# Hybrid encoder layer: neighbourhood attention, gated linear recurrence, merge, layer norm

A Trainium2 kernel in Tile, and a series of changes to it. Each change is traced through the code, then its result is given.

The kernel normalises 1024 tokens in eight 128-token tiles and projects them with matmuls whose operands are split into high and low float32r parts, some through a seven-product block scheme. Intermediate results go to DRAM scratch tensors and are loaded again by later phases. Attention runs per head: `score_unit` fills `probs` for the next head while `head_pv` transposes the current head's probabilities and accumulates them against `vv` in two PSUM banks, with matmuls of the recurrent branch issued between as filler. The recurrence uses gate matmuls, activation functions and a scan on the Vector engine; both branches are then merged, projected and normalised. The Tensor engine keeps the order of the code, as the Vector engine does in `layer_norm_last`, and other ordering comes from tracked tile dependencies and from the slots of each tag, with eight PSUM banks under the tag `bank`.

## The reference

~~~python
import math
import jax, jax.numpy as jnp
from jax import lax
import numpy as np
D_MODEL = 1024
BATCH = 1
SEQ = 1024
DEPTH = 1
GRID_W = 64
N_HEADS_A = 8
HEAD_DIM = 64
W_ATTN = N_HEADS_A * HEAD_DIM
WIN_H = 8
WIN_W = 16
N_BLOCKS_B = 8
BLOCK_W = 64
W_LRU = N_BLOCKS_B * BLOCK_W
CONV_W = 4
C_LRU = 8.0
SPLITS = (W_ATTN, W_ATTN, W_ATTN, W_ATTN, W_LRU, W_LRU, D_MODEL, D_MODEL)
D_IN = sum(SPLITS)
ALPHA = (2 * DEPTH) ** 0.25
BETA = (8 * DEPTH) ** -0.25
LN_EPS = 1e-5
kernel_name = "hybrid_natten_rglru_deepnorm_encoder"
def layer_norm(x, g, b):
    xf = x.astype(jnp.float32)
    mu = jnp.mean(xf, axis=-1, keepdims=True)
    var = jnp.mean(jnp.square(xf - mu), axis=-1, keepdims=True)
    y = (xf - mu) * lax.rsqrt(var + LN_EPS)
    return (y * g.astype(jnp.float32) + b.astype(jnp.float32)).astype(x.dtype)
def neighbourhood_attention(q, k, v, rpb):
    B, S, H, Dh = q.shape
    rows = S // GRID_W
    kh = min(WIN_H, rows)
    r = jnp.arange(rows)
    c = jnp.arange(GRID_W)
    rs = jnp.clip(r - kh // 2, 0, rows - kh)
    cs = jnp.clip(c - WIN_W // 2, 0, GRID_W - WIN_W)
    key_r = rs[:, None] + jnp.arange(kh)[None, :]
    key_c = cs[:, None] + jnp.arange(WIN_W)[None, :]
    dr = key_r - r[:, None] + (WIN_H - 1)
    dc = key_c - c[:, None] + (WIN_W - 1)
    n_keys = kh * WIN_W
    scale = Dh ** -0.5
    q_rows = (q * scale).reshape(B, rows, GRID_W, H, Dh).transpose(1, 0, 2, 3, 4)
    def row_fn(args):
        q_row, kr, drr = args
        idx = (kr[None, :, None] * GRID_W + key_c[:, None, :]).reshape(GRID_W, n_keys)
        k_g = k[:, idx]
        v_g = v[:, idx]
        bias = rpb[:, drr[:, None, None], dc[None, :, :]]
        bias = bias.transpose(0, 2, 1, 3).reshape(H, GRID_W, n_keys).astype(jnp.float32)
        s = jnp.einsum('bqhd,bqnhd->bhqn', q_row, k_g).astype(jnp.float32) + bias[None]
        p = jax.nn.softmax(s, axis=-1).astype(v.dtype)
        return jnp.einsum('bhqn,bqnhd->bqhd', p, v_g)
    o = lax.map(row_fn, (q_rows, key_r, dr))
    return o.transpose(1, 0, 2, 3, 4).reshape(B, S, H * Dh)
def centred_depthwise_conv(u, w, b):
    S = u.shape[1]
    left = CONV_W // 2
    up = jnp.pad(u, ((0, 0), (left, CONV_W - 1 - left), (0, 0)))
    out = sum(up[:, j:j + S] * w[j] for j in range(CONV_W))
    return out + b
def _lin_combine(e1, e2):
    a1, b1 = e1
    a2, b2 = e2
    return a1 * a2, a2 * b1 + b2
def rg_lru(x, w_gate, b_gate, lam, reverse):
    B, S, W = x.shape
    xb = x.reshape(B, S, N_BLOCKS_B, BLOCK_W)
    g = jnp.einsum('bsnd,gnde->gbsne', xb, w_gate) + b_gate[:, None, None]
    g = jax.nn.sigmoid(g.astype(jnp.float32)).reshape(2, B, S, W)
    r_gate, i_gate = g[0], g[1]
    log_a = -C_LRU * jax.nn.softplus(-lam.astype(jnp.float32)) * r_gate
    a = jnp.exp(log_a)
    mult = jnp.sqrt(-jnp.expm1(2.0 * log_a))
    first = S - 1 if reverse else 0
    pos = jnp.arange(S)[None, :, None]
    mult = jnp.where(pos == first, 1.0, mult)
    bx = mult * i_gate * x.astype(jnp.float32)
    _, h = lax.associative_scan(_lin_combine, (a, bx), axis=1, reverse=reverse)
    return h.astype(x.dtype)
def hybrid_layer(x, w_in, rpb, conv_w, conv_b, gate_w, gate_b, lam, w_ba, w_bb, b_merge, w_out, ln_g, ln_b):
    B, S, D = x.shape
    proj = x @ w_in
    offs = list(np.cumsum(SPLITS)[:-1])
    q, k, v, z_a, u, z_b, g_a, g_b = jnp.split(proj, offs, axis=-1)
    hs = (B, S, N_HEADS_A, HEAD_DIM)
    attn = neighbourhood_attention(q.reshape(hs), k.reshape(hs), v.reshape(hs), rpb)
    y_a = attn * jax.nn.silu(z_a)
    u = centred_depthwise_conv(u, conv_w, conv_b)
    h = rg_lru(u, gate_w[0], gate_b[0], lam[0], False) + rg_lru(u, gate_w[1], gate_b[1], lam[1], True)
    y_b = h * jax.nn.silu(z_b)
    m = jax.nn.sigmoid(g_a + b_merge[0]) * (y_a @ w_ba) + jax.nn.sigmoid(g_b + b_merge[1]) * (y_b @ w_bb)
    out = m @ w_out
    return layer_norm(ALPHA * x + out, ln_g, ln_b)
def setup_inputs(seed: int = 0) -> dict:
    key = jax.random.key(seed)
    ks = jax.random.split(key, 16)
    f32 = jnp.float32
    D = D_MODEL
    x = jax.random.normal(ks[0], (BATCH, SEQ, D), f32)
    emb_ln_g = 1.0 + 0.01 * jax.random.normal(ks[1], (D,), f32)
    emb_ln_b = 0.01 * jax.random.normal(ks[2], (D,), f32)
    w_in = jax.random.normal(ks[3], (DEPTH, D, D_IN), f32) * D ** -0.5
    rpb = 0.1 * jax.random.normal(ks[4], (DEPTH, N_HEADS_A, 2 * WIN_H - 1, 2 * WIN_W - 1), f32)
    conv_w = jax.random.normal(ks[5], (DEPTH, CONV_W, W_LRU), f32) * CONV_W ** -0.5
    conv_b = 0.01 * jax.random.normal(ks[6], (DEPTH, W_LRU), f32)
    lru_gate_w = jax.random.normal(ks[7], (DEPTH, 2, 2, N_BLOCKS_B, BLOCK_W, BLOCK_W), f32) * BLOCK_W ** -0.5
    lru_gate_b = 0.01 * jax.random.normal(ks[8], (DEPTH, 2, 2, N_BLOCKS_B, BLOCK_W), f32)
    a_c = jax.random.uniform(ks[9], (DEPTH, 2, W_LRU), f32, 0.9, 0.999)
    a_base = a_c ** (1.0 / C_LRU)
    lru_lambda = jnp.log(a_base) - jnp.log1p(-a_base)
    w_branch_attn = jax.random.normal(ks[10], (DEPTH, W_ATTN, D), f32) * (W_ATTN ** -0.5) * BETA
    w_branch_lru = jax.random.normal(ks[11], (DEPTH, W_LRU, D), f32) * (W_LRU ** -0.5) * BETA
    b_merge = 0.01 * jax.random.normal(ks[12], (DEPTH, 2, D), f32)
    w_out = jax.random.normal(ks[13], (DEPTH, D, D), f32) * (D ** -0.5) * BETA
    ln_g = 1.0 + 0.01 * jax.random.normal(ks[14], (DEPTH, D), f32)
    ln_b = 0.01 * jax.random.normal(ks[15], (DEPTH, D), f32)
    return {"x": x, "emb_ln_g": emb_ln_g, "emb_ln_b": emb_ln_b, "w_in": w_in, "rpb": rpb,
            "conv_w": conv_w, "conv_b": conv_b, "lru_gate_w": lru_gate_w, "lru_gate_b": lru_gate_b,
            "lru_lambda": lru_lambda, "w_branch_attn": w_branch_attn, "w_branch_lru": w_branch_lru,
            "b_merge": b_merge, "w_out": w_out, "ln_g": ln_g, "ln_b": ln_b}
def reference(x, emb_ln_g, emb_ln_b, w_in, rpb, conv_w, conv_b, lru_gate_w, lru_gate_b, lru_lambda,
              w_branch_attn, w_branch_lru, b_merge, w_out, ln_g, ln_b):
    h = layer_norm(x, emb_ln_g, emb_ln_b)
    for l in range(DEPTH):
        h = hybrid_layer(h, w_in[l], rpb[l], conv_w[l], conv_b[l], lru_gate_w[l], lru_gate_b[l],
                         lru_lambda[l], w_branch_attn[l], w_branch_lru[l], b_merge[l], w_out[l],
                         ln_g[l], ln_b[l])
    return h
_drawn_inputs = setup_inputs
def setup_inputs(seed=0):
    import zlib
    import numpy as np
    out = dict(_drawn_inputs(seed))
    spreads = {}
    factors = {'emb_ln_g': 5.257,
     'emb_ln_b': 4.091,
     'rpb': 8.0,
     'conv_b': 5.943,
     'lru_gate_b': 64.0,
     'w_branch_attn': 3.997,
     'b_merge': 35.963,
     'ln_g': 33.115,
     'ln_b': 32.956}
    for name, (base, spread) in spreads.items():
        noise = np.random.default_rng([zlib.crc32(name.encode()), seed]).standard_normal(out[name].shape)
        drawn = base * np.exp(spread * noise) if base else spread * noise
        out[name] = __import__('jax').numpy.asarray(drawn.astype(out[name].dtype))
    for name, factor in factors.items():
        out[name] = (out[name] * factor).astype(out[name].dtype)
    return out
~~~

## The kernel

This version passes the check below.

~~~python
import math
from contextlib import ExitStack
import concourse.bass as bass
import concourse.tile as tile
from concourse import mybir
from concourse._compat import with_exitstack
from concourse.masks import make_identity
F32 = mybir.dt.float32
F32R = mybir.dt.float32r
AF = mybir.ActivationFunctionType
ALU = mybir.AluOpType
P = 128
S = 1024
D = 1024
NK = D // P
H = 8
DH = 64
GR, GC = 16, 64
NT = S // P
HALF = 512
ALPHA = 2.0 ** 0.25
EPS = 1e-5
C_LRU = 8.0
N_PAIR = 14
LEAD, QKP, POOLED = 2, 6, 4
LATE = 11
BLOCKS = (1, 6, 0, 2, 3, 4, 5, 7)
SCORES = (0, 1, 2, 5, 6, 7, 3, 4)
PV_LAG = 3
FILL = (1, 4, 7)
POOL_T = (1, 3, 4, 6)
PRE = (0, 6)
WARM = 70
LRU_SLOTS = [(0, 0, 'c'), (1, 0, 0), (2, 0, 1), (2, 1, 'c'), (3, 1, 0), (4, 1, 1), (5, 2, 'c'), (6, 2, 0), (7, 2, 1), (7, 3, 'c'), (9, 3, 0), (10, 3, 1)]
BIAS_W = 7 * P
SM_CW, SM_CB, SM_GB, SM_LAM, SM_BM, SM_N = 0, 16, 20, 36, 44, 60
TILES = [(slice(0, GR), slice(8 * i, 8 * i + 8)) for i in range(NT)]
def near(t):
    return range(max(t - 1, 0), min(t + 2, NT))
def tiled(ap, n):
    return ap[:, n * HALF:(n + 1) * HALF].rearrange("p (j r c) -> p j r c", r=GR, c=8)
def gridded(ap, n):
    return ap.rearrange("p (r j c) -> p j r c", r=GR, c=8)[:, 4 * n:4 * n + 4]
@with_exitstack
def encoder_kernel(ctx, tc, x, gb, w_qk, w_v, w_s, w_ba, w_bb, w_gate, smalls, bias, w_out, out):
    nc = tc.nc
    V, A, G, PE, SP = nc.vector, nc.scalar, nc.gpsimd, nc.tensor, nc.sync
    def pool(name, side="left", **kw):
        return tc.alloc_tile_pool(name=name, bufs=1, side=side, reuse_waits="tile", **kw)
    ps = tc.alloc_tile_pool(name="ps", bufs=8, space=bass.MemoryType.PSUM)
    dram = tc.alloc_tile_pool(name="dram", bufs=1, space=bass.MemoryType.DRAM)
    cst = pool("cst")
    hb = pool("hb")
    hb12 = pool("hb12", "right")
    def bank(name):
        return ps.tile([P, HALF], F32, tag="bank", name=name)
    h_d = dram.tile([NT, P, D], F32, name="h_d")
    v_d = dram.tile([NT, P, H, 2 * DH], F32, name="v_d")
    q_d = dram.tile([4, 2, 2, DH, S], F32, name="q_d")
    k_d = dram.tile([4, 2, P, S], F32, name="k_d")
    za_d = dram.tile([4, P, S], F32, name="za_d")
    zb_d = dram.tile([4, P, S], F32, name="zb_d")
    yb_d = dram.tile([4, P, S], F32, name="yb_d")
    ga_d = dram.tile([NK, P, S], F32, name="ga_d")
    gb_d = dram.tile([NK, P, S], F32, name="gb_d")
    ident = cst.tile([P, P], F32, name="ident")
    make_identity(nc, ident[:])
    eps_t = cst.tile([P, 1], F32, name="eps_t")
    V.memset(eps_t[:], EPS)
    warm = cst.tile([P, 1], F32, name="warm")
    A.activation(warm[:], eps_t[:], AF.Sqrt)
    sm = cst.tile([P, SM_N], F32, name="sm")
    def pair(pl, shape, name, **kw):
        return [pl.tile(shape, F32R, name=f"{name}_{c}", **({**kw, "tag": kw["tag"] + c} if "tag" in kw else kw))
                for c in "hl"]
    B11 = pair(hb, [P, 4, HALF], "b11")
    B21 = pair(hb, [P, 4, HALF], "b21")
    B22 = pair(hb, [P, 4, HALF], "b22")
    B12 = pair(hb12, [P, 4, HALF], "b12")
    blocks = [[B11, B12], [B21, B22]]
    def lo_of(eng, lo, full, hi):
        eng.tensor_tensor(lo, full, hi.bitcast(F32), ALU.subtract)
    def mm3(o, ops, quantum=None, late=False):
        prods = [[(lh, rh), (ll, rh), (lh, rl)] for (lh, ll), (rh, rl) in ops]
        if late:
            prods = [[p[:2] for p in prods], [p[2:] for p in prods]]
            prods = prods[0] + prods[1]
        prods = [p for q in prods for p in q]
        for i, (a, b) in enumerate(prods):
            PE.matmul(o, a, b, start=(i == 0), stop=(i == len(prods) - 1))
            if quantum and i % quantum == quantum - 1:
                yield
    def run(gen):
        for _ in gen:
            pass
    wpl = pool("wpl", "right")
    def plain_w(src, nk, name):
        st = wpl.tile([P, nk, P], F32, tag="ws", bufs=2, name=name + "_s")
        hi, lo = pair(wpl, [P, nk, P], name, tag="w", bufs=2)
        SP.dma_start(st[:], src)
        A.copy(hi[:], st[:])
        lo_of(G, lo[:], st[:], hi[:])
        return hi, lo
    qk_w = {}
    def qk_prep(m):
        if m < 8:
            qk_w[m] = plain_w(w_qk[m], NK, f"wqk{m}")
    ln = pool("ln")
    wv = pair(ln, [P, NK, HALF], "wv")
    gb_t = ln.tile([P, 2, D], F32, name="gb_t")
    def layer_norm(pl, z, g, b, o, name, tmp, pooled=False, parts=1, chunks=2, done=None):
        st = pl.tile([P, 4, 6], F32, tag="st", bufs=3, name=name + "st")
        mv = pl.tile([P, 2], F32, tag="mv", bufs=3, name=name + "mv")
        sd = pl.tile([P, 1], F32, tag="sd", bufs=3, name=name + "sd")
        ve = pl.tile([P, 2], F32, tag="ve", bufs=3, name=name + "ve")
        for c in range(chunks):
            V.bn_stats(st[:, c, :], z[:, c * D // chunks:(c + 1) * D // chunks])
        V.bn_aggr(mv[:], st[:, :chunks, :])
        A.activation(sd[:], mv[:, 1:2], AF.Sqrt, bias=eps_t[:])
        V.tensor_scalar(ve[:, 0:1], mv[:, 1:2], EPS, None, ALU.add)
        V.reciprocal(sd[:], sd[:])
        V.scalar_tensor_tensor(ve[:, 1:2], sd[:], sd[:], ve[:, 0:1], ALU.mult, ALU.mult)
        V.tensor_scalar(ve[:, 1:2], ve[:, 1:2], -0.5, 1.5, ALU.mult, ALU.add)
        V.tensor_tensor(sd[:], sd[:], ve[:, 1:2], ALU.mult)
        if pooled:
            V.tensor_scalar(tmp, z, mv[:, 0:1], sd[:], ALU.subtract, ALU.mult)
            G.tensor_tensor(tmp, tmp, g, ALU.mult)
            G.tensor_tensor(o, tmp, b, ALU.add)
        else:
            for c in range(parts):
                sl = slice(c * D // parts, (c + 1) * D // parts)
                V.scalar_tensor_tensor(tmp[:, sl], z[:, sl], mv[:, 0:1], g[:, sl], ALU.subtract, ALU.mult)
                V.scalar_tensor_tensor(o[:, sl], tmp[:, sl], sd[:], b[:, sl], ALU.mult, ALU.add)
                if done is not None:
                    done(sl)
    def layer_norm_last(pl, z, gb, r, dst):
        st = pl.tile([P, 4, 6], F32, name="last_st")
        mv = pl.tile([P, 2], F32, name="last_mv")
        sd, v1, v2 = (pl.tile([P, 1], F32, name=f"last_{c}") for c in range(3))
        for c in range(4):
            V.bn_stats(st[:, c, :], z[:, c * 256:(c + 1) * 256])
        V.bn_aggr(mv[:], st[:])
        A.activation(sd[:], mv[:, 1:2], AF.Sqrt, bias=eps_t[:])
        steps = [lambda: V.tensor_scalar(v1[:], mv[:, 1:2], EPS, None, ALU.add),
                 lambda: V.reciprocal(sd[:], sd[:]),
                 lambda: V.scalar_tensor_tensor(v2[:], sd[:], sd[:], v1[:], ALU.mult, ALU.mult),
                 lambda: V.tensor_scalar(v2[:], v2[:], -0.5, 1.5, ALU.mult, ALU.add)]
        cuts = [(c * 256, (c + 1) * 256) for c in range(4)]
        for (a, b), f in zip(cuts, steps):
            f()
            V.scalar_tensor_tensor(z[:, a:b], z[:, a:b], mv[:, 0:1], gb[:, 0, a:b], ALU.subtract, ALU.mult)
        V.tensor_tensor(sd[:], sd[:], v2[:], ALU.mult)
        for a, b in cuts:
            V.scalar_tensor_tensor(r[:, a:b], z[:, a:b], sd[:], gb[:, 1, a:b], ALU.mult, ALU.add)
            SP.dma_start(dst[:, a:b], r[:, a:b])
    xs = {}
    def load_x(i):
        xs[i] = ln.tile([P, D], F32, tag="x", bufs=3, name=f"x{i}")
        if i == 0:
            for c in range(2):
                SP.dma_start(xs[i][:, c * HALF:(c + 1) * HALF], x[i][:, c * HALF:(c + 1) * HALF])
        else:
            SP.dma_start(xs[i][:], x[i])
    def load_wv(c):
        sl = slice(2 * c, 2 * c + 2)
        st = ln.tile([P, 2, HALF], F32, tag="wvs", bufs=4, name=f"wvs{c}")
        SP.dma_start(st[:], w_v[:, sl, :])
        A.copy(wv[0][:, sl, :], st[:])
        lo_of(V if c == 3 else G, wv[1][:, sl, :], st[:], wv[0][:, sl, :])
    zero = ln.tile([P, P], mybir.dt.bfloat16, name="zero")
    G.memset(zero[:], 0.0)
    clock = bank("clock")
    for _ in range(WARM):
        PE.matmul(clock[:, :P], zero[:], zero[:], start=True, stop=True)
    load_x(0)
    for c in range(2):
        SP.dma_start(gb_t[:, c, :], gb[c:c + 1, :].partition_broadcast(P))
    load_wv(0)
    load_x(1)
    for c in range(1, 4):
        load_wv(c)
    SP.dma_start(sm[:], smalls)
    def ln_stage(i):
        if i + 2 < NT:
            load_x(i + 2)
        h = ln.tile([P, D], F32, tag="h", bufs=2, name=f"h{i}")
        layer_norm(ln, xs[i][:], gb_t[:, 0, :], gb_t[:, 1, :], h[:], f"ln{i}", xs[i][:], pooled=i >= POOLED, parts=2 if i < 2 else 1)
        SP.dma_start(h_d[i], h[:])
        ti = slice((i % 4) * P, (i % 4 + 1) * P)
        for kk in range(2):
            tp = bank(f"tp{i}_{kk}")
            for k4 in range(4):
                k = 4 * kk + k4
                PE.transpose(tp[:, k4 * P:(k4 + 1) * P], h[:, k * P:(k + 1) * P], ident[:])
            src = tp[:].rearrange("p (k t) -> p k t", k=4)
            hi, lo = blocks[kk][i // 4]
            A.copy(hi[:, :, ti], src)
            lo_of(V, lo[:, :, ti], src, hi[:, :, ti])
    def v_stage(i):
        ti = slice((i % 4) * P, (i % 4 + 1) * P)
        o = bank(f"v{i}")
        yield from mm3(o[:], [([t[:, k, ti] for t in blocks[kk][i // 4]], [t[:, 4 * kk + k, :] for t in wv])
                              for kk in range(2) for k in range(4)], quantum=12, late=i == 0)
        yield
        vs = ln.tile([P, H, 2, DH], F32R, tag="vs", bufs=2, name=f"vs{i}")
        src = o[:].rearrange("p (h d) -> p h d", d=DH)
        A.copy(vs[:, :, 0, :], src)
        lo_of(V, vs[:, :, 1, :], src, vs[:, :, 0, :])
        SP.dma_start(v_d[i], vs[:].rearrange("p h z d -> p h (z d)").bitcast(F32))
    ln_stage(0)
    for i in range(NT):
        v = v_stage(i)
        next(v)
        if i < LEAD:
            next(v)
            next(v)
        if i + 1 < NT:
            ln_stage(i + 1)
        run(v)
        if i == QKP:
            qk_prep(0)
    ln.release()
    qkp = pool("qkp", "right")
    ht = pool("ht")
    T1 = pair(ht, [P, 4, HALF], "t1")
    T2 = pair(ht, [P, 4, HALF], "t2")
    T3 = pair(ht, [P, 4, HALF], "t3")
    T4 = pair(ht, [P, 4, HALF], "t4")
    def t_stage(k):
        def f(t):
            return t[:, k, :].bitcast(F32)
        t1, t2, tt, tu = (qkp.tile([P, HALF], F32, tag=f"tt{c}", name=f"tt{c}_{k}") for c in range(4))
        V.tensor_tensor(t1[:], f(B12[0]), f(B11[0]), ALU.subtract)
        V.tensor_tensor(tt[:], f(B12[1]), f(B11[1]), ALU.subtract)
        V.tensor_tensor(t1[:], t1[:], tt[:], ALU.add)
        V.tensor_tensor(t2[:], f(B22[0]), t1[:], ALU.subtract)
        V.tensor_tensor(t2[:], t2[:], f(B22[1]), ALU.add)
        V.tensor_tensor(tt[:], f(B22[0]), f(B12[0]), ALU.subtract)
        V.tensor_tensor(tu[:], f(B22[1]), f(B12[1]), ALU.subtract)
        V.tensor_tensor(tt[:], tt[:], tu[:], ALU.add)
        V.tensor_tensor(tu[:], f(B21[0]), t2[:], ALU.subtract)
        V.tensor_tensor(tu[:], tu[:], f(B21[1]), ALU.add)
        for t, (hi, lo) in ((t1, T1), (t2, T2), (tt, T3), (tu, T4)):
            A.copy(hi[:, k, :], t[:])
            lo_of(G, lo[:, k, :], t[:], hi[:, k, :])
    wsp = pool("wsp")
    OPS = ("a11", "a12", "s4", "s2", "s1", "s3", "a22")
    s_w = {}
    def s_prep(p):
        if p >= N_PAIR:
            return
        st = [wsp.tile([P, 2, 4, P], F32, tag=f"a{c}", name=f"a{p}_{c}") for c in range(2)]
        for c in range(2):
            SP.dma_start(st[c][:], w_s[p, c])
        a11, a21, a12, a22 = st[0][:, 0], st[0][:, 1], st[1][:, 0], st[1][:, 1]
        s = [wsp.tile([P, 4, P], F32, tag=f"s{c}", name=f"s{p}_{c}") for c in range(4)]
        w = {o: pair(wsp, [P, 4, P], f"w{o}_{p}", tag="w" + o) for o in OPS}
        V.tensor_tensor(s[0][:], a21, a22, ALU.add)
        V.tensor_tensor(s[1][:], s[0][:], a11, ALU.subtract)
        V.tensor_tensor(s[2][:], a11, a21, ALU.subtract)
        V.tensor_tensor(s[3][:], a12, s[1][:], ALU.subtract)
        full = dict(a11=a11, a12=a12, a22=a22, s1=s[0][:], s2=s[1][:], s3=s[2][:], s4=s[3][:])
        for o in OPS:
            V.tensor_copy(w[o][0][:], full[o])
            lo_of(G, w[o][1][:], full[o], w[o][0][:])
        s_w[p] = w
    def s_run(p, consume):
        w = s_w.pop(p)
        def product(a, b):
            o = bank(f"{a}_{p}")
            run(mm3(o[:], [([t[:, k, :] for t in w[a]], [t[:, k, :] for t in b]) for k in range(4)]))
            return o
        u1, u2, u3, u4 = (ev.tile([P, HALF], F32, tag=f"u{c}", name=f"u{c}_{p}") for c in range(1, 5))
        A.copy(u1[:], product("a11", B11)[:])
        consume(0, 0, u1, product("a12", B21))
        o3 = product("s4", B22)
        V.tensor_tensor(u2[:], u1[:], product("s2", T2)[:], ALU.add)
        o = product("s1", T1)
        V.tensor_tensor(u4[:], u2[:], o[:], ALU.add)
        consume(0, 1, u4, o3)
        V.tensor_tensor(u3[:], u2[:], product("s3", T3)[:], ALU.add)
        consume(1, 1, u3, o)
        consume(1, 0, u3, product("a22", T4))
    for m in range(8):
        qk_prep(m + 1)
        if m == 7:
            s_prep(0)
        hi, lo = (qkp.tile([P, S], F32R, tag="qk" + c, bufs=2, name=f"qk{c}{m}") for c in "hl")
        for n in range(2):
            o = bank(f"qk{m}_{n}")
            run(mm3(o[:], [([t[:, 4 * kk + k, :] for t in qk_w[m]], [t[:, k, :] for t in blocks[kk][n]])
                           for kk in range(2) for k in range(4)]))
            sl = slice(n * HALF, (n + 1) * HALF)
            if m < 4:
                A.activation(hi[:, sl], o[:], AF.Copy, scale=0.125)
                V.scalar_tensor_tensor(lo[:, sl], o[:], 0.125, hi[:, sl].bitcast(F32), ALU.mult, ALU.subtract)
            else:
                A.copy(hi[:, sl], o[:])
                lo_of(V, lo[:, sl], o[:], hi[:, sl])
        for z, t in enumerate((hi, lo)):
            if m < 4:
                SP.dma_start(q_d[m, :, z], t[:].bitcast(F32))
            else:
                SP.dma_start(k_d[m - 4, z], t[:].bitcast(F32))
        if m % 2 == 0:
            t_stage(m // 2)
    qkp.release()
    wpl.release()
    hb12.release()
    ev = pool("ev")
    lru = pool("lru", "right")
    sp = lru.tile([P, 8], F32, name="sp")
    nsp = lru.tile([P, 8], F32, name="nsp")
    t0, t1, t2 = (lru.tile([P, 8], F32, name=f"sp{c}") for c in range(3))
    lam = sm[:, SM_LAM:SM_LAM + 8]
    V.tensor_scalar(t0[:], lam, -1.0, None, ALU.mult)
    V.tensor_tensor(t0[:], lam, t0[:], ALU.min)
    A.activation(t0[:], t0[:], AF.Exp)
    V.tensor_scalar(t1[:], t0[:], 2.0, None, ALU.add)
    V.reciprocal(t1[:], t1[:])
    V.tensor_tensor(t0[:], t0[:], t1[:], ALU.mult)
    V.tensor_tensor(t1[:], t0[:], t0[:], ALU.mult)
    V.tensor_scalar(t2[:], t1[:], 1.0 / 21.0, 1.0 / 19.0, ALU.mult, ALU.add)
    for n in (17, 15, 13, 11, 9, 7, 5, 3, 1):
        V.tensor_tensor(t2[:], t2[:], t1[:], ALU.mult)
        V.tensor_scalar(t2[:], t2[:], 1.0 / n, None, ALU.add)
    V.tensor_tensor(t2[:], t2[:], t0[:], ALU.mult)
    V.tensor_scalar(t0[:], lam, -1.0, 0.0, ALU.mult, ALU.max)
    V.scalar_tensor_tensor(t0[:], t2[:], 2.0, t0[:], ALU.mult, ALU.add)
    V.tensor_scalar(sp[:], t0[:], C_LRU, None, ALU.mult)
    V.tensor_scalar(nsp[:], t0[:], -C_LRU, None, ALU.mult)
    ups, ucs, hsum = {}, {}, {}
    def value(name, add, o):
        c = ev.tile([P, HALF], F32, tag="ct", bufs=2, name=name)
        V.tensor_tensor(c[:], add[:], o[:], ALU.add)
        return c[:]
    def take_u(m0):
        for m in (m0, m0 + 1):
            up = lru.tile([P, S + 3], F32, tag="up", bufs=2, name=f"up{m}")
            V.memset(up[:, 0:2], 0.0)
            V.memset(up[:, S + 2:S + 3], 0.0)
            ups[m] = up
        def consume(mi, n, add, o):
            V.tensor_tensor(gridded(ups[m0 + mi][:, 2:2 + S], n), tiled(add[:], 0), tiled(o[:], 0), ALU.add)
        return consume
    def take_z(dst, m0, name):
        def consume(mi, n, add, o):
            c = value(f"{name}c{m0}{mi}{n}", add, o)
            z = ev.tile([P, HALF], F32, tag="z", bufs=3, name=f"{name}{m0}{mi}{n}")
            A.activation(z[:], c, AF.Sigmoid)
            V.tensor_tensor(z[:], z[:], c, ALU.mult)
            SP.dma_start(dst[m0 + mi][:, n * HALF:(n + 1) * HALF], z[:])
        return consume
    def take_g(dst, m0, col, name):
        def consume(mi, n, add, o):
            c = value(f"{name}c{m0}{mi}{n}", add, o)
            z = ev.tile([P, HALF], F32, tag="z", bufs=3, name=f"{name}{m0}{mi}{n}")
            A.activation(z[:], c, AF.Sigmoid, bias=sm[:, col + m0 + mi:col + m0 + mi + 1])
            A.dma_start(dst[m0 + mi][:, n * HALF:(n + 1) * HALF], z[:])
        return consume
    def conv_stage(t):
        up = ups.pop(t)
        uc = lru.tile([P, S], F32, tag="uc", name=f"uc{t}")
        u = pair(lru, [P, S], f"u{t}", tag="u")
        cw = SM_CW + 4 * t
        V.tensor_scalar(uc[:], up[:, 0:S], sm[:, cw:cw + 1], sm[:, SM_CB + t:SM_CB + t + 1], ALU.mult, ALU.add)
        for j in range(1, 4):
            V.scalar_tensor_tensor(uc[:], up[:, j:j + S], sm[:, cw + j:cw + j + 1], uc[:], ALU.mult, ALU.add)
        A.copy(u[0][:], uc[:])
        lo_of(V, u[1][:], uc[:], u[0][:])
        gs = lru.tile([P, 4, P], F32, tag="gs", name=f"gw{t}")
        gw = pair(lru, [P, 4, P], f"gw{t}", tag="gw")
        SP.dma_start(gs[:], w_gate[t])
        A.copy(gw[0][:], gs[:])
        lo_of(G, gw[1][:], gs[:], gw[0][:])
        ucs[t] = (uc, u, gw)
    def gate_stage(t, d):
        uc, u, gw = ucs[t]
        rt, it, at = (lru.tile([P, S], F32, tag=c, name=f"{c}{t}_{d}") for c in "ria")
        wt = lru.tile([P, S], F32, tag="wh", bufs=2, name=f"w{t}_{d}")
        for g, dst in ((0, rt), (1, it)):
            col = SM_GB + (d * 2 + g) * 4 + t
            for n in range(2):
                sl = slice(n * HALF, (n + 1) * HALF)
                o = bank(f"g{t}{d}{g}{n}")
                run(mm3(o[:], [([x_[:, 2 * d + g, :] for x_ in gw], [x_[:, sl] for x_ in u])]))
                A.activation(dst[:, sl], o[:], AF.Sigmoid, bias=sm[:, col:col + 1])
        e = d * 4 + t
        A.activation(at[:], rt[:], AF.Exp, scale=nsp[:, e:e + 1])
        A.activation(wt[:], rt[:], AF.Tanh, scale=sp[:, e:e + 1])
        A.activation(rt[:], at[:], AF.Square)
        V.scalar_tensor_tensor(rt[:], rt[:], 1.0, wt[:], ALU.add, ALU.mult)
        A.activation(rt[:], rt[:], AF.Sqrt)
        first = S - 1 if d else 0
        V.memset(rt[:, first:first + 1], 1.0)
        G.tensor_tensor(it[:], it[:], uc[:], ALU.mult)
        G.tensor_tensor(it[:], it[:], rt[:], ALU.mult)
        st = -1 if d else 1
        V.tensor_tensor_scan(wt[:, ::st], at[:, ::st], it[:, ::st], 0.0, ALU.mult, ALU.add)
        if d == 0:
            hsum[t] = wt
        else:
            h0 = hsum[t]
            for n in range(2):
                hs, zs = (ev.tile([P, HALF], F32, tag="z", bufs=3, name=f"{c}s{t}_{n}") for c in "hz")
                SP.dma_start(zs[:], zb_d[t][:, n * HALF:(n + 1) * HALF])
                V.tensor_tensor(tiled(hs[:], 0), gridded(wt[:], n), gridded(h0[:], n), ALU.add)
                V.tensor_tensor(hs[:], hs[:], zs[:], ALU.mult)
                SP.dma_start(yb_d[t][:, n * HALF:(n + 1) * HALF], hs[:])
    late = {}
    def late_pools():
        lru.release()
        late["ybp"] = pool("ybp", "right")
        late["wb"] = pool("wb", "right")
        late["yb"] = pair(late["ybp"], [P, 4, S], "yb")
    def yb_stage(t):
        y = late["yb"]
        for n in range(2):
            sl = slice(n * HALF, (n + 1) * HALF)
            ys = late["wb"].tile([P, HALF], F32, tag="ys", bufs=2, name=f"yb{t}_{n}")
            SP.dma_start(ys[:], yb_d[t][:, sl])
            A.copy(y[0][:, t, sl], ys[:])
            lo_of(V, y[1][:, t, sl], ys[:], y[0][:, t, sl])
    takes = [lambda: take_u(0), lambda: take_z(zb_d, 0, "zb"), lambda: take_z(za_d, 0, "za"),
             lambda: take_z(za_d, 2, "za"), lambda: take_u(2), lambda: take_z(zb_d, 2, "zb")]
    takes += [lambda j=j: take_g(ga_d, 2 * j, SM_BM, "ga") for j in range(4)]
    takes += [lambda j=j: take_g(gb_d, 2 * j, SM_BM + 8, "gb") for j in range(4)]
    after = {}
    for slot, t, what in LRU_SLOTS:
        f = (lambda t=t: conv_stage(t)) if what == "c" else (lambda t=t, d=what: gate_stage(t, d))
        after.setdefault(slot, []).append(f)
    after[LATE] = after.get(LATE, []) + [late_pools] + [lambda t=t: yb_stage(t) for t in range(4)]
    for p in range(N_PAIR):
        s_prep(p + 1)
        s_run(p, takes[p]())
        for f in after.get(p, ()):
            f()
    yb, wb = late["yb"], late["wb"]
    for pl in (ev, wsp, ht, hb):
        pl.release()
    mp = pool("mp", "right")
    m = [mp.tile([P, S], F32, name=f"m{j}") for j in range(NK)]
    yap = pool("yap", "right")
    ya = pair(yap, [P, 4, S], "ya")
    gp = pool("gp", "right")
    at0 = pool("at0")
    at1 = pool("at1")
    b_w = {}
    def b_prep(which, j):
        if j >= NK:
            return
        st = wb.tile([P, 4, P], F32, tag="ws", bufs=2, name=f"wb{which}{j}_s")
        hi, lo = pair(wb, [P, 4, P], f"wb{which}{j}", tag="wb", bufs=2)
        SP.dma_start(st[:], (w_ba, w_bb)[which][j])
        A.copy(hi[:], st[:])
        lo_of(G, lo[:], st[:], hi[:])
        b_w[which, j] = hi, lo
    def branch(which, j, y, quantum=None):
        if (which, j) not in b_w:
            b_prep(which, j)
        w = b_w.pop((which, j))
        for n in range(2):
            sl = slice(n * HALF, (n + 1) * HALF)
            g = gp.tile([P, HALF], F32, tag="g", bufs=4, name=f"g{which}{j}{n}")
            SP.dma_start(g[:], (ga_d, gb_d)[which][j][:, sl])
            o = bank(f"mb{which}{j}{n}")
            yield from mm3(o[:], [([t[:, k, :] for t in w], [t[:, k, sl] for t in y]) for k in range(4)],
                           quantum=quantum)
            if which == 1:
                V.tensor_tensor(m[j][:, sl], g[:], o[:], ALU.mult)
            else:
                V.tensor_tensor(g[:], g[:], o[:], ALU.mult)
                V.tensor_tensor(m[j][:, sl], m[j][:, sl], g[:], ALU.add)
    def filler():
        for j in range(NK):
            b_prep(1, j + 1)
            yield from branch(1, j, yb, quantum=6)
        b_prep(0, 0)
    fill = filler()
    def quantum(n=1):
        for _ in range(n):
            next(fill, None)
    b_prep(1, 0)
    probs = [[at1.tile([P, P * len(near(t))], F32, name=f"p{z}_{t}") for t in range(NT)] for z in range(2)]
    pt13, pt46 = (pair(at1, [P, HALF], f"pt{b}") for b in (13, 46))
    for z in range(2):
        G.memset(pt13[z][:, 3 * P:].bitcast(F32), 0.0)
        G.memset(pt46[z][:, :P].bitcast(F32), 0.0)
    wide = {1: pt13, 3: pt13, 4: pt46, 6: pt46}
    heads, vvs = {}, {}
    def load_head(h):
        hp, e = divmod(h, 2)
        q, kh, kl = (at0.tile([P, S], F32R, tag=c, bufs=2, name=f"{c}{h}") for c in ("qs", "kh", "kl"))
        bt = at0.tile([P, BIAS_W], F32, tag="bias", bufs=2, name=f"bias{h}")
        SP.dma_start(q[:].bitcast(F32), q_d[hp, e].rearrange("z d s -> (z d) s"))
        for z, t in enumerate((kh, kl)):
            for y in range(2):
                SP.dma_start(t[64 * y:64 * y + 64, :].bitcast(F32), k_d[hp, z, 64 * e:64 * e + 64, :])
        SP.dma_start(bt[:], bias[h])
        heads[h] = (q, kh, kl, bt)
        if e == 0:
            vvs[hp] = {b: at0.tile([P, 2, 2 * DH], F32R, tag=f"vv{b}", name=f"vv{hp}_{b}") for b in BLOCKS}
            for b in BLOCKS:
                SP.dma_start(vvs[hp][b][:].bitcast(F32), v_d[b, :, h:h + 2])
    def score_unit(h, t):
        q, kh, kl, bt = heads[h]
        keys = slice(near(t).start * P, near(t).stop * P)
        w = P * len(near(t))
        b0 = 0 if t == 0 else 5 * P if t == NT - 1 else 2 * P
        lq = q[:, t * P:(t + 1) * P]
        o = bank(f"s{h}_{t}")
        PE.matmul(o[:, :w], lq, kh[:, keys], start=True, stop=False)
        PE.matmul(o[:, :w], lq, kl[:, keys], start=False, stop=True)
        s = at0.tile([P, 3 * P], F32, tag="s", bufs=3, name=f"sc{h}_{t}")
        st = at0.tile([P, 4], F32, tag="sst", bufs=8, name=f"sst{h}_{t}")
        V.tensor_tensor_reduce(s[:, :w], o[:, :w], bt[:, b0:b0 + w], -1.0, 3.0e38, ALU.add, ALU.min,
                               accum_out=st[:, 0:1])
        pv = probs[h % 2][t][:]
        A.activation(pv, s[:, :w], AF.Exp, bias=st[:, 0:1], scale=-1.0, accum_out=st[:, 1:2])
        V.reciprocal(st[:, 2:3], st[:, 1:2])
        (G if t in POOL_T and h > 1 else V).tensor_scalar(pv, pv, st[:, 2:3], None, ALU.mult)
    attns = {}
    def head_pv(h):
        hp, e = divmod(h, 2)
        if e == 0:
            attns[hp] = at1.tile([P, S], F32, tag="attn", bufs=2, name=f"attn{hp}")
        attn = attns[hp]
        vv = vvs[hp]
        rows = slice(64 * e, 64 * e + 64)
        acc, pts = {}, {}
        def transposes(b):
            w = P * len(near(b))
            tp = bank(f"pt{h}_{b}")
            for n, t in enumerate(near(b)):
                z = near(t).index(b)
                PE.transpose(tp[:, n * P:(n + 1) * P], probs[h % 2][t][:, z * P:(z + 1) * P], ident[:])
            a = P if b in (4, 6) else 0
            pt = wide[b] if b in wide else pair(at1, [P, 3 * P], f"pt{h}_{b}", tag="pt", bufs=3)
            A.copy(pt[0][:, a:a + w], tp[:, :w])
            lo_of(V, pt[1][:, a:a + w], tp[:, :w], pt[0][:, a:a + w])
            pts[b] = pt
        def products(b):
            lo, hi = P * near(b).start, P * near(b).stop
            for z, pt in enumerate(pts[b]):
                if b in (1, 6) and z == 0:
                    cuts = [(b // 4, 0, 0, HALF)]
                elif b in (3, 4):
                    cuts = [(0, 256, 0, 256), (1, 0, 256, 256)]
                else:
                    cuts = [(b // 4, lo % HALF, P if b == 6 else 0, hi - lo)]
                for g, d, a, w in cuts:
                    new = g not in acc
                    if new:
                        acc[g] = bank(f"pv{h}_{g}")
                    PE.matmul(acc[g][:, d:d + w], vv[b][:, e, :], pt[:, a:a + w],
                              start=new, stop=(z == 1 and b == (4, 7)[g]))
            if b in (4, 7):
                finish(b // 7)
        def finish(g):
            o, sl = acc[g], slice(g * HALF, (g + 1) * HALF)
            t = at1.tile([64, HALF], F32, tag="pvt", bufs=2, name=f"pvt{h}_{g}")
            A.copy(t[:], o[64:128, :])
            V.tensor_tensor(attn[rows, sl], o[0:64, :], t[:], ALU.add)
        for c in range(NT + PV_LAG):
            if c < NT:
                transposes(BLOCKS[c])
            if c >= PV_LAG:
                products(BLOCKS[c - PV_LAG])
            if c < NT and h + 1 < H:
                score_unit(h + 1, SCORES[c])
            if c in FILL:
                quantum()
    with tc.high_priority():
        load_head(0)
    quantum(PRE[0])
    for t in SCORES:
        score_unit(0, t)
    quantum(PRE[1])
    for h in range(H):
        if h + 1 < H:
            load_head(h + 1)
        head_pv(h)
        if h % 2:
            hp = h // 2
            attn = attns[hp]
            zs = at1.tile([P, S], F32, tag="za", bufs=1, name=f"za{hp}")
            SP.dma_start(zs[:], za_d[hp])
            eng = V if hp == 3 else G
            for n in range(2):
                sl = slice(n * HALF, (n + 1) * HALF)
                eng.tensor_tensor(attn[:, sl], attn[:, sl], zs[:, sl], ALU.mult)
                A.copy(ya[0][:, hp, sl], attn[:, sl])
                lo_of(eng, ya[1][:, hp, sl], attn[:, sl], ya[0][:, hp, sl])
    for _ in fill:
        pass
    at1.release()
    at0.release()
    wop = pool("wop")
    mtp = pool("mtp")
    wo = []
    def wo_prep(k):
        st = wop.tile([P, D], F32, tag="wos", bufs=2, name=f"wo{k}_s")
        hi, lo = pair(wop, [P, D], f"wo{k}")
        SP.dma_start(st[:], w_out[k * P:(k + 1) * P, :])
        A.copy(hi[:], st[:])
        lo_of(G, lo[:], st[:], hi[:])
        wo.append((hi, lo))
    def m_split(i):
        mt = pair(mtp, [P, NK, P], f"mt{i}", tag="m", bufs=2)
        for j in range(NK):
            src = m[j][:, i * P:(i + 1) * P]
            A.copy(mt[0][:, j, :], src)
            lo_of(V, mt[1][:, j, :], src, mt[0][:, j, :])
        return mt
    for j in range(NK):
        b_prep(0, j + 1)
        wo_prep(j)
        run(branch(0, j, ya))
    mts = {0: m_split(0), 1: m_split(1)}
    res = {}
    def load_res(i):
        if i < NT:
            res[i] = mtp.tile([P, D], F32, tag="res", bufs=3, name=f"res{i}")
            SP.dma_start(res[i][:], h_d[i])
    load_res(0)
    load_res(1)
    for pl in (gp, yap):
        pl.release()
    op = pool("op", "right")
    gb2 = op.tile([P, 2, D], F32, name="gb2")
    for c in range(2):
        SP.dma_start(gb2[:, c, :], gb[2 + c:3 + c, :].partition_broadcast(P))
    for i in range(NT):
        load_res(i + 2)
        if i not in mts:
            mts[i] = m_split(i)
        mt = mts[i]
        z = op.tile([P, D], F32, tag="z", bufs=2, name=f"z{i}")
        cuts = (0, 512, 1024) if i < NT - 1 else (0, 512, 768, 1024)
        for a, b in zip(cuts, cuts[1:]):
            o = bank(f"o{i}_{a}")
            run(mm3(o[:, :b - a], [([t[:, k, :] for t in mt], [t[:, a:b] for t in wo[k]]) for k in range(NK)]))
            V.scalar_tensor_tensor(z[:, a:b], res[i][:, a:b], ALPHA, o[:, :b - a], ALU.mult, ALU.add)
        r = op.tile([P, D], F32, tag="r", bufs=2, name=f"r{i}")
        if i < NT - 1:
            layer_norm(op, z[:], gb2[:, 0, :], gb2[:, 1, :], r[:], f"lo{i}", z[:])
            SP.dma_start(out[i], r[:])
        else:
            with tc.manual_schedule(engines={V.engine}):
                layer_norm_last(op, z, gb2, r, out[i])
    for pl in (op, mp, wb, late["ybp"], mtp, wop, cst, dram, ps):
        pl.release()
def _bias_layout():
    import numpy as np
    cells = []
    rs = np.clip(np.arange(GR) - 4, 0, GR - 8)
    R = np.arange(GR)[:, None, None, None, None]
    c = np.arange(8)[None, :, None, None, None]
    kr = np.arange(GR)[None, None, None, :, None]
    for c0, cs, blocks in ((0, 0, (0, 1)), (8, None, (0, 1, 2)), (56, 48, (6, 7))):
        kc = 8 * np.array(blocks)[None, None, :, None, None] + np.arange(8)
        first = c0 + c - 8 if cs is None else cs
        dr, dc = kr - R + 7, kc - (c0 + c) + 15
        ok = (kr >= rs[R]) & (kr < rs[R] + 8) & (kc >= first) & (kc < first + 16)
        shape = (GR, 8, len(blocks), GR, 8)
        cells.append([np.broadcast_to(t, shape).reshape(P, -1) for t in (dr, dc, ok)])
    return [np.concatenate([c[n] for c in cells], axis=1) for n in range(3)]
def kernel(**inputs):
    import numpy as np
    import concourse.bacc as bacc
    from concourse.bass_utils import run_bass_kernel_spmd
    g = {k: np.asarray(v) for k, v in inputs.items()}
    f = np.float32
    w_in = g["w_in"][0]
    wt = w_in.reshape(NK, P, 40, P).transpose(2, 1, 0, 3)
    branch = [w[0].reshape(4, P, NK, P).transpose(2, 1, 0, 3) for w in (g["w_branch_attn"], g["w_branch_lru"])]
    heads = [16, 20, 12, 14, 18, 22, 24, 26, 28, 30, 32, 34, 36, 38]
    w_s = np.stack([np.stack([np.stack([wt[m + c][:, 4 * kk:4 * kk + 4] for c in range(2)], axis=1)
                              for kk in range(2)]) for m in heads])
    gates = np.zeros((2, 2, 4, P, P), f)
    gw = g["lru_gate_w"][0].reshape(2, 2, 4, 2, 64, 64)
    gates[:, :, :, :64, :64] = gw[:, :, :, 0]
    gates[:, :, :, 64:, 64:] = gw[:, :, :, 1]
    smalls = np.concatenate([
        g["conv_w"][0].reshape(4, 4, P).transpose(2, 1, 0).reshape(P, 16),
        g["conv_b"][0].reshape(4, P).T,
        g["lru_gate_b"][0].reshape(2, 2, 4, P).transpose(3, 0, 1, 2).reshape(P, 16),
        g["lru_lambda"][0].reshape(2, 4, P).transpose(2, 0, 1).reshape(P, 8),
        g["b_merge"][0].reshape(2, NK, P).transpose(2, 0, 1).reshape(P, 16)], axis=1)
    dr, dc, ok = _bias_layout()
    bias = np.full((H, P, BIAS_W), -1e30, f)
    bias[:, ok] = g["rpb"][0][:, dr[ok], dc[ok]]
    xg = g["x"][0].reshape(GR, GC, D)
    args = {
        "x": np.stack([xg[rows, cols].reshape(P, D) for rows, cols in TILES]),
        "gb": np.stack([g["emb_ln_g"], g["emb_ln_b"], g["ln_g"][0], g["ln_b"][0]]),
        "w_qk": wt[:8],
        "w_v": w_in[:, 1024:1536].reshape(NK, P, HALF).transpose(1, 0, 2),
        "w_s": w_s,
        "w_ba": branch[0],
        "w_bb": branch[1],
        "w_gate": gates.transpose(2, 3, 0, 1, 4).reshape(4, P, 4, P),
        "smalls": smalls,
        "bias": bias,
        "w_out": g["w_out"][0],
    }
    nc = bacc.Bacc("TRN2", target_bir_lowering=False, num_devices=1, dynamic_dma_scratch_size=1024)
    arrays, aps = {}, []
    for name, a in args.items():
        a = np.ascontiguousarray(a)
        arrays[f"in_{name}_dram"] = a
        aps.append(nc.dram_tensor(f"in_{name}_dram", a.shape, mybir.dt.from_np(a.dtype), kind="ExternalInput").ap())
    o = nc.dram_tensor("out_0_dram", (NT, P, D), F32, kind="ExternalOutput").ap()
    with tile.TileContext(nc, schedule_with_timeline_sim=True) as tc:
        with tc.manual_schedule(engines={nc.tensor.engine}):
            encoder_kernel(tc, *aps, o)
    r = run_bass_kernel_spmd(nc, [arrays], core_ids=[0])
    got = np.asarray(r.results[0]["out_0_dram"])
    res = np.empty((GR, GC, D), f)
    for i, (rows, cols) in enumerate(TILES):
        res[rows, cols] = got[i].reshape(rows.stop - rows.start, cols.stop - cols.start, D)
    return res.reshape(1, S, D)
~~~

## The check

Each version is built for the chip and then run in the instruction-level simulator with its race detector on. The run must end, and the outputs must be finite and agree with the reference within bounds. A version can fail by a data race (a PSUM bank conflict among them), a semaphore race, a deadlock, NaN or inf, wrong values, a read of memory that it has not written, or a refusal by the build. The simulator fills memory that was never written with NaN and refuses most reads of bytes that still belong to an earlier tile. Tile gives a tile its slot at its first write; tiles of one tag take their slots in the order in which the code first writes them, while other ready work may be reordered; a deadlock over slots is found when the kernel is built.

## Change 1, to the kernel above

~~~diff
--- before.py
+++ after.py
@@ -499,9 +499,10 @@
         SP.dma_start(bt[:], bias[h])
         heads[h] = (q, kh, kl, bt)
         if e == 0:
-            vvs[hp] = {b: at0.tile([P, 2, 2 * DH], F32R, tag=f"vv{b}", name=f"vv{hp}_{b}") for b in BLOCKS}
-            for b in BLOCKS:
-                SP.dma_start(vvs[hp][b][:].bitcast(F32), v_d[b, :, h:h + 2])
+            vvs[hp] = [at0.tile([P, 2, 2, 2 * DH], F32R, tag=f"vv{c}", name=f"vv{hp}_{c}") for c in range(4)]
+            for c in range(4):
+                SP.dma_start(vvs[hp][c][:].bitcast(F32),
+                             v_d[2 * c:2 * c + 2, :, h:h + 2].rearrange("t p h d -> p t h d"))
     def score_unit(h, t):
         q, kh, kl, bt = heads[h]
         keys = slice(near(t).start * P, near(t).stop * P)
@@ -552,7 +553,7 @@
                     new = g not in acc
                     if new:
                         acc[g] = bank(f"pv{h}_{g}")
-                    PE.matmul(acc[g][:, d:d + w], vv[b][:, e, :], pt[:, a:a + w],
+                    PE.matmul(acc[g][:, d:d + w], vv[b // 2][:, b % 2, e, :], pt[:, a:a + w],
                               start=new, stop=(z == 1 and b == (4, 7)[g]))
             if b in (4, 7):
                 finish(b // 7)
~~~

The change replaces the eight per-block `vvs` tiles of a head pair with four tiles of two blocks each, loads each with one rearranged DMA from `v_d`, and indexes them by `b // 2` and `b % 2`. Two things are to be checked: whether `vv[b // 2][:, b % 2, e, :]` holds block `b` of head `h`, and whether each `vv{c}` slot is reloaded only after its last matmul.

`load_head` takes this branch when `e == 0`, so `h` is even and `h:h + 2` is the pair. Tile `c` receives blocks `2 * c` and `2 * c + 1` of `v_d`, and `"t p h d -> p t h d"` acts on the DRAM side, which leaves the block on axis 1 and the head on axis 2. Block 6 is therefore tile 3, index 0, and block 7 is tile 3, index 1. The slice has 128 columns, 64 high and 64 low, so it fits the 128-partition bank.

Each `vv{c}` has one slot of 2 x 2 x 128 x 4 = 2048 bytes a partition, and four of them make the same 8192 bytes as eight tiles of 1024. `load_head(2)` is issued ahead of `head_pv(1)`, which still reads pair 0. The DMA is the new tile's first write, so it waits for every matmul on the old tile. Of the `vv` tiles those matmuls need only pair 0's. Head 2's scores use `qs`, `kh`, `kl` and `bias`, loaded into the slots that head 0's scores have already left, and other ready loads may pass the waiting DMA. The first reader of pair 1 is in `head_pv(2)`, so no circle forms.

Verdict: it passes the check.

Result: the version passed the check.

## Change 2, on top of change 1

~~~diff
--- before.py
+++ after.py
@@ -26,10 +26,10 @@
 LATE = 11
 BLOCKS = (1, 6, 0, 2, 3, 4, 5, 7)
 SCORES = (0, 1, 2, 5, 6, 7, 3, 4)
-PV_LAG = 3
+PV_LAG = 2
 FILL = (1, 4, 7)
-POOL_T = (1, 3, 4, 6)
-PRE = (0, 6)
+POOL_T = (1, 2, 3, 4, 5, 6)
+PRE = (1, 5)
 WARM = 70
 LRU_SLOTS = [(0, 0, 'c'), (1, 0, 0), (2, 0, 1), (2, 1, 'c'), (3, 1, 0), (4, 1, 1), (5, 2, 'c'), (6, 2, 0), (7, 2, 1), (7, 3, 'c'), (9, 3, 0), (10, 3, 1)]
 BIAS_W = 7 * P
@@ -519,7 +519,7 @@
         pv = probs[h % 2][t][:]
         A.activation(pv, s[:, :w], AF.Exp, bias=st[:, 0:1], scale=-1.0, accum_out=st[:, 1:2])
         V.reciprocal(st[:, 2:3], st[:, 1:2])
-        (G if t in POOL_T and h > 1 else V).tensor_scalar(pv, pv, st[:, 2:3], None, ALU.mult)
+        (G if 0 < t < 7 and h > 1 else V).tensor_scalar(pv, pv, st[:, 2:3], None, ALU.mult)
     attns = {}
     def head_pv(h):
         hp, e = divmod(h, 2)
~~~

The change sets `PV_LAG` to 2 and `PRE` to (1, 5), and moves the normalisation of score tiles 2 and 5 to the Pool engine for heads above 1. Two things are to be checked: whether `pt13` and `pt46` are read by `products` before the next `transposes` rewrites them, and whether the accumulation opened by `quantum(PRE[0])` keeps its bank through the first scores.

`pt13` serves blocks 1 and 3, at positions 0 and 4 of `BLOCKS`; `pt46` serves blocks 6 and 4, at positions 1 and 5. With a lag of 2, `products(1)` is issued at `c` = 2 and `transposes(3)` at 4; `products(6)` at 3 and `transposes(4)` at 5. The next head rewrites `pt13` at its `c` = 0, after `products(3)` at 6, and `pt46` at its `c` = 1, after `products(4)` at 7. Every read stands ahead of the rewrite in the code, and the tracked dependency keeps it there.

`quantum(1)` issues six of the twelve matmuls of the first filler sum and leaves its bank open. Eight `score_unit` calls follow, with seven other banks. A score bank is released when `tensor_tensor_reduce` has read it, which needs the `s` slots and the head's loads, nothing of the filler. The open tile keeps its bank until `quantum(5)` issues the other six matmuls. The test `0 < t < 7` sends tiles 1 to 6 to the Pool engine with operands `pv` and `st`, both in SBUF, and `transposes` reads `pv` after that write.

Verdict: it passes the check.

Result: the version passed the check.

## Change 3, on top of change 2

~~~diff
--- before.py
+++ after.py
@@ -24,8 +24,8 @@
 N_PAIR = 14
 LEAD, QKP, POOLED = 2, 6, 4
 LATE = 11
-BLOCKS = (1, 6, 0, 2, 3, 4, 5, 7)
-SCORES = (0, 1, 2, 5, 6, 7, 3, 4)
+BLOCKS = (1, 0, 2, 6, 3, 4, 5, 7)
+SCORES = (0, 1, 2, 3, 5, 6, 7, 4)
 PV_LAG = 2
 FILL = (1, 4, 7)
 POOL_T = (1, 2, 3, 4, 5, 6)
@@ -519,7 +519,7 @@
         pv = probs[h % 2][t][:]
         A.activation(pv, s[:, :w], AF.Exp, bias=st[:, 0:1], scale=-1.0, accum_out=st[:, 1:2])
         V.reciprocal(st[:, 2:3], st[:, 1:2])
-        (G if 0 < t < 7 and h > 1 else V).tensor_scalar(pv, pv, st[:, 2:3], None, ALU.mult)
+        (G if t in POOL_T and h > 1 else V).tensor_scalar(pv, pv, st[:, 2:3], None, ALU.mult)
     attns = {}
     def head_pv(h):
         hp, e = divmod(h, 2)
~~~

The change reorders `BLOCKS` and `SCORES` and selects the normalisation engine through `POOL_T` instead of a range test. Two things are to be checked: whether the first matmul into each `acc[g]` clears and covers the columns that later ones accumulate into, and whether `products(6)` reads `pt46` before `transposes(4)` writes it.

`products(1)` runs at `c` = 2, and its `z == 0` cut `(0, 0, 0, HALF)` opens `acc[0]` over all 512 columns. `products(6)` runs at `c` = 5, ahead of `products(3)` at 6, and opens `acc[1]` with `(1, 0, 0, HALF)`. Later cuts lie inside these 512 columns, so every footprint is uniformly set and this place holds.

Block 6 now stands at position 3 of `BLOCKS` and block 4 at position 5, and both use `pt46`. `transposes(6)` fills columns 128 to 511 at `c` = 3. At `c` = 5 the loop body calls `transposes(BLOCKS[5])`, which is block 4, and only then `products(BLOCKS[3])`, which is block 6. `transposes(4)` overwrites columns 128 to 511 of both halves of `pt46` with the probabilities of tiles 3 to 5. The dependencies follow code order, so `products(6)` waits for this write and reads it.

The values of block 6 are then multiplied by block 4's probabilities and added to tiles 5, 6 and 7, in every head. No race is involved; the attention of those tiles is wrong. The `POOL_T` test picks tiles 1 to 6, the same set.

Verdict: it gives wrong values.

Result: the version gave wrong values.

~~~text
output 0 (1, 1024, 1024): relative error 4.695e-01 (under 2e-2 is asked for); farthest at (0, 115, 255): -55.37822723388672 for 108.66741943359375
~~~

## Change 4, to the kernel above

~~~diff
--- before.py
+++ after.py
@@ -34,6 +34,7 @@
 LRU_SLOTS = [(0, 0, 'c'), (1, 0, 0), (2, 0, 1), (2, 1, 'c'), (3, 1, 0), (4, 1, 1), (5, 2, 'c'), (6, 2, 0), (7, 2, 1), (7, 3, 'c'), (9, 3, 0), (10, 3, 1)]
 BIAS_W = 7 * P
 SM_CW, SM_CB, SM_GB, SM_LAM, SM_BM, SM_N = 0, 16, 20, 36, 44, 60
+HALVES = ((slice(0, 64), slice(64, P)), (slice(64, P), slice(0, 64)))
 TILES = [(slice(0, GR), slice(8 * i, 8 * i + 8)) for i in range(NT)]
 def near(t):
     return range(max(t - 1, 0), min(t + 2, NT))
@@ -361,30 +362,33 @@
     def conv_stage(t):
         up = ups.pop(t)
         uc = lru.tile([P, S], F32, tag="uc", name=f"uc{t}")
-        u = pair(lru, [P, S], f"u{t}", tag="u")
+        us = [lru.tile([P, S], F32R, tag=f"us{b}", name=f"us{t}_{b}") for b in range(2)]
         cw = SM_CW + 4 * t
         V.tensor_scalar(uc[:], up[:, 0:S], sm[:, cw:cw + 1], sm[:, SM_CB + t:SM_CB + t + 1], ALU.mult, ALU.add)
         for j in range(1, 4):
             V.scalar_tensor_tensor(uc[:], up[:, j:j + S], sm[:, cw + j:cw + j + 1], uc[:], ALU.mult, ALU.add)
-        A.copy(u[0][:], uc[:])
-        lo_of(V, u[1][:], uc[:], u[0][:])
+        for b, (own, other) in enumerate(HALVES):
+            A.copy(us[b][own], uc[own])
+            lo_of(V, us[b][other], uc[own], us[b][own])
         gs = lru.tile([P, 4, P], F32, tag="gs", name=f"gw{t}")
         gw = pair(lru, [P, 4, P], f"gw{t}", tag="gw")
         SP.dma_start(gs[:], w_gate[t])
         A.copy(gw[0][:], gs[:])
         lo_of(G, gw[1][:], gs[:], gw[0][:])
-        ucs[t] = (uc, u, gw)
+        ucs[t] = (uc, us, gw)
     def gate_stage(t, d):
-        uc, u, gw = ucs[t]
+        uc, us, gw = ucs[t]
         rt, it, at = (lru.tile([P, S], F32, tag=c, name=f"{c}{t}_{d}") for c in "ria")
         wt = lru.tile([P, S], F32, tag="wh", bufs=2, name=f"w{t}_{d}")
-        for g, dst in ((0, rt), (1, it)):
-            col = SM_GB + (d * 2 + g) * 4 + t
+        for b, (own, other) in enumerate(HALVES):
+            col = SM_GB + (d * 2 + b) * 4 + t
             for n in range(2):
                 sl = slice(n * HALF, (n + 1) * HALF)
-                o = bank(f"g{t}{d}{g}{n}")
-                run(mm3(o[:], [([x_[:, 2 * d + g, :] for x_ in gw], [x_[:, sl] for x_ in u])]))
-                A.activation(dst[:, sl], o[:], AF.Sigmoid, bias=sm[:, col:col + 1])
+                o = bank(f"g{t}{d}{b}{n}")
+                for z, w in enumerate(gw):
+                    PE.matmul(o[:], w[:, 2 * d + b, :], us[b][:, sl], start=z == 0, stop=z == 1)
+                A.activation(rt[own, sl], o[own, :], AF.Sigmoid, bias=sm[own, col:col + 1])
+                A.activation(it[own, sl], o[other, :], AF.Sigmoid, bias=sm[other, col:col + 1])
         e = d * 4 + t
         A.activation(at[:], rt[:], AF.Exp, scale=nsp[:, e:e + 1])
         A.activation(wt[:], rt[:], AF.Tanh, scale=sp[:, e:e + 1])
@@ -677,14 +681,15 @@
     heads = [16, 20, 12, 14, 18, 22, 24, 26, 28, 30, 32, 34, 36, 38]
     w_s = np.stack([np.stack([np.stack([wt[m + c][:, 4 * kk:4 * kk + 4] for c in range(2)], axis=1)
                               for kk in range(2)]) for m in heads])
-    gates = np.zeros((2, 2, 4, P, P), f)
-    gw = g["lru_gate_w"][0].reshape(2, 2, 4, 2, 64, 64)
-    gates[:, :, :, :64, :64] = gw[:, :, :, 0]
-    gates[:, :, :, 64:, 64:] = gw[:, :, :, 1]
+    gw = g["lru_gate_w"][0].transpose(0, 2, 3, 1, 4).reshape(2, 4, 2, 64, 2, 64)
+    gw = np.stack([gw[:, :, 0], gw[:, :, 1, :, ::-1]], axis=2).reshape(2, 4, 2, 64, P)
+    gates = np.concatenate([gw, gw], axis=3).transpose(1, 3, 0, 2, 4).reshape(4, P, 4, P)
+    gbias = g["lru_gate_b"][0].transpose(0, 2, 1, 3).reshape(2, 4, 2, 2, 64)
+    gbias = np.stack([gbias[:, :, 0], gbias[:, :, 1, ::-1]], axis=2).reshape(2, 4, 2, P)
     smalls = np.concatenate([
         g["conv_w"][0].reshape(4, 4, P).transpose(2, 1, 0).reshape(P, 16),
         g["conv_b"][0].reshape(4, P).T,
-        g["lru_gate_b"][0].reshape(2, 2, 4, P).transpose(3, 0, 1, 2).reshape(P, 16),
+        gbias.transpose(3, 0, 2, 1).reshape(P, 16),
         g["lru_lambda"][0].reshape(2, 4, P).transpose(2, 0, 1).reshape(P, 8),
         g["b_merge"][0].reshape(2, NK, P).transpose(2, 0, 1).reshape(P, 16)], axis=1)
     dr, dc, ok = _bias_layout()
@@ -699,7 +704,7 @@
         "w_s": w_s,
         "w_ba": branch[0],
         "w_bb": branch[1],
-        "w_gate": gates.transpose(2, 3, 0, 1, 4).reshape(4, P, 4, P),
+        "w_gate": gates,
         "smalls": smalls,
         "bias": bias,
         "w_out": g["w_out"][0],
~~~

The change packs high and low parts of each 64-channel gate block into opposite halves of `us[b]`, computes both gates of a block with two matmuls, and rearranges the host's weights and biases accordingly. Two things are to be checked: whether `us[b]` and the duplicated rows of `gw` agree in every product term, and whether gate columns and biases match the `own` and `other` halves.

`us[b][own]` receives the high part of `uc[own]` and `us[b][other]` the low part of the same 64 channels; both inputs of `lo_of` start at `own`. The host's `np.concatenate([gw, gw], axis=3)` repeats the 64 weight rows, so rows 0 to 63 equal rows 64 to 127 and the half in which each part lies does not matter. One matmul gives W times (high + low), and the two over `gw` add the weight's high and low parts: four products, each over the same 512 columns.

The final reshape puts direction and block at index `2 * d + b`. For `b` = 0 the columns are gate 0, then gate 1; for `b` = 1, `::-1` puts gate 1 first. Output partitions `own` are 0 to 63 and 64 to 127 respectively, so `o[own, :]` is gate 0 and `o[other, :]` gate 1 in both cases, written to `rt[own, sl]` and `it[own, sl]`. `gbias` has the same reversal, and `transpose(3, 0, 2, 1)` makes its column `(d * 2 + b) * 4 + t`, which is `col` without the offset `SM_GB`. Two blocks and two halves of 512 fill `rt` and `it`.

Verdict: it passes the check.

Result: the version passed the check.

## Change 5, on top of change 4

~~~diff
--- before.py
+++ after.py
@@ -689,7 +689,7 @@
     smalls = np.concatenate([
         g["conv_w"][0].reshape(4, 4, P).transpose(2, 1, 0).reshape(P, 16),
         g["conv_b"][0].reshape(4, P).T,
-        gbias.transpose(3, 0, 2, 1).reshape(P, 16),
+        g["lru_gate_b"][0].reshape(2, 2, 4, P).transpose(3, 0, 1, 2).reshape(P, 16),
         g["lru_lambda"][0].reshape(2, 4, P).transpose(2, 0, 1).reshape(P, 8),
         g["b_merge"][0].reshape(2, NK, P).transpose(2, 0, 1).reshape(P, 16)], axis=1)
     dr, dc, ok = _bias_layout()
~~~

The change builds the gate-bias columns of `smalls` from `lru_gate_b` ordered by direction, gate and channel tile, in place of the packed `gbias`. Two things are to be checked: whether `sm[own, col:col + 1]` holds the first gate's bias for block `b`, and whether `sm[other, col:col + 1]` holds the second gate's bias for that same block.

`reshape(2, 2, 4, P).transpose(3, 0, 1, 2)` gives column `(d * 2 + g) * 4 + t`, whose rows 0 to 63 are gate `g` of the tile's first block and rows 64 to 127 gate `g` of its second. `gate_stage` reads `col = SM_GB + (d * 2 + b) * 4 + t`, so the block index `b` now selects a gate. For `b` = 0, `sm[own, ...]` is gate 0 of block 0, which is right. For `b` = 1, `own` is rows 64 to 127, and they hold gate 1 of block 1, while `rt[own, sl]` needs gate 0.

`sm[other, ...]` must be gate 1 of block `b`. For `b` = 0, rows 64 to 127 hold gate 0 of block 1. For `b` = 1, rows 0 to 63 hold gate 1 of block 0. Both are wrong, so three of the four pairings take a foreign bias.

The array still has shape `(P, 16)`, so nothing stops the build. The inputs scale `lru_gate_b` by 0.01 x 64 = 0.64, so the sigmoid arguments shift by that order. `rt` and `it` enter every scan step, and the recurrent branch comes out wrong.

Verdict: it gives wrong values.

Result: the version gave wrong values.

~~~text
output 0 (1, 1024, 1024): relative error 4.507e-02 (under 2e-2 is asked for); farthest at (0, 452, 200): -8.59175968170166 for 1.7074750661849976
~~~

## Change 6, to the kernel above

~~~diff
--- before.py
+++ after.py
@@ -26,10 +26,10 @@
 LATE = 11
 BLOCKS = (1, 6, 0, 2, 3, 4, 5, 7)
 SCORES = (0, 1, 2, 5, 6, 7, 3, 4)
-PV_LAG = 3
+PV_LAG = 2
 FILL = (1, 4, 7)
-POOL_T = (1, 3, 4, 6)
-PRE = (0, 6)
+POOL_T = (1, 2, 3, 4, 5, 6)
+PRE = (1, 5)
 WARM = 70
 LRU_SLOTS = [(0, 0, 'c'), (1, 0, 0), (2, 0, 1), (2, 1, 'c'), (3, 1, 0), (4, 1, 1), (5, 2, 'c'), (6, 2, 0), (7, 2, 1), (7, 3, 'c'), (9, 3, 0), (10, 3, 1)]
 BIAS_W = 7 * P
~~~

The change sets `PV_LAG` to 2, extends `POOL_T` to tiles 1 through 6, and splits the filler quanta around the first scores as one and five. Two things are to be checked: whether each use of `pt13` and `pt46` is consumed before the next block is written there, and whether the bank that `quantum(PRE[0])` opens is kept until its sum is complete.

The loop in `head_pv` now has `NT + PV_LAG` = 10 steps, and `products` handles position `c - 2` of `BLOCKS`. `pt13` is written by `transposes(1)` at step 0, read by `products(1)` at 2, rewritten by `transposes(3)` at 4 and read at 6. `pt46` is written for block 6 at step 1, read at 3, rewritten for block 4 at 5 and read at 7. The next head starts again at its steps 0 and 1, after those reads. Each rewrite follows its read by code order, which the tracked dependency preserves.

`quantum(PRE[0])` issues one step of the filler: six of twelve products into one open bank. The eight scores of head 0 share the seven banks left. Each is freed once `tensor_tensor_reduce` has read it, and that read depends on nothing the filler still owes. `quantum(PRE[1])` then resumes the same generator and completes the sum in the same tile.

The larger `POOL_T` adds tiles 2 and 5 for heads above 1. Their operands `pv` and `st` lie in the SBUF pools `at1` and `at0`, and `PE.transpose` waits for the scaled `pv`.

Verdict: it passes the check.

Result: the version passed the check.
